# A change to a kernel

A Trainium2 kernel in Tile for eight cores. Each change is traced through the code before it is run; then its result is given, and at the end why.

## The inputs

From the reference program:

~~~python
D_MODEL = 1024
BATCH = 1
SEQ = 256
DEPTH = 2
CHUNK = 64
Q_BLOCK = 128
RMS_EPS = 1e-6
LRU_WIDTH = D_MODEL // 2
LRU_BLOCKS = 8
LRU_BLOCK_DIM = LRU_WIDTH // LRU_BLOCKS
CONV_WIDTH = 4
LRU_C = 8.0
MLSTM_WIDTH = D_MODEL // 2
MLSTM_HEADS = 4
MLSTM_HEAD_DIM = MLSTM_WIDTH // MLSTM_HEADS
AB_IN_COLS = 2 * LRU_WIDTH + 4 * MLSTM_WIDTH + 2 * MLSTM_HEADS
AB_OUT_WIDTH = LRU_WIDTH + MLSTM_WIDTH
DIFF_HEADS = 8
DIFF_V_DIM = D_MODEL // DIFF_HEADS
DIFF_QK_DIM = DIFF_V_DIM // 2
DIFF_WIDTH = DIFF_HEADS * DIFF_V_DIM
N_GROUPS = 4
EXPERTS_PER_GROUP = 8
N_EXPERTS = N_GROUPS * EXPERTS_PER_GROUP
TOP_K = 2
EXPERT_FF = D_MODEL // 2
N_AB_LAYERS = (DEPTH + 1) // 2
N_DIFF_LAYERS = DEPTH // 2
kernel_name = 'chunk_causal_hybrid_rglru_mlstm_diffattn_hmoe'
~~~

The reference program's inputs, by name, type and shape, before any split over the cores:

~~~text
x: bfloat16 [1, 256, 1024]
norm_mix_g: bfloat16 [2, 1024]
norm_ffn_g: bfloat16 [2, 1024]
ab_w_in: bfloat16 [1, 1024, 3080]
ab_w_out: bfloat16 [1, 1024, 1024]
lru_conv_w: bfloat16 [1, 4, 512]
lru_conv_b: bfloat16 [1, 512]
lru_w_r: bfloat16 [1, 8, 64, 64]
lru_b_r: bfloat16 [1, 512]
lru_w_i: bfloat16 [1, 8, 64, 64]
lru_b_i: bfloat16 [1, 512]
lru_lambda: bfloat16 [1, 512]
mlstm_b_i: bfloat16 [1, 4]
mlstm_b_f: bfloat16 [1, 4]
mlstm_norm_g: bfloat16 [1, 4, 128]
diff_w_qkv: bfloat16 [1, 1024, 3072]
diff_w_o: bfloat16 [1, 1024, 1024]
diff_lambda_q1: bfloat16 [1, 64]
diff_lambda_k1: bfloat16 [1, 64]
diff_lambda_q2: bfloat16 [1, 64]
diff_lambda_k2: bfloat16 [1, 64]
diff_norm_g: bfloat16 [1, 8, 128]
moe_w_group: bfloat16 [2, 1024, 4]
moe_b_group: bfloat16 [2, 4]
moe_w_expert: bfloat16 [2, 1024, 32]
moe_b_expert: bfloat16 [2, 32]
moe_w_up: bfloat16 [2, 32, 1024, 1024]
moe_w_down: bfloat16 [2, 32, 512, 1024]
final_norm_g: bfloat16 [1024]
~~~

## The kernel

This version passes the check below.

~~~python
import math
import numpy as np
import ml_dtypes
import concourse.bass as bass
from concourse import mybir
BF = mybir.dt.bfloat16
HF = mybir.dt.float16
F32 = mybir.dt.float32
I32 = mybir.dt.int32
AF = mybir.ActivationFunctionType
ALU = mybir.AluOpType
AX = mybir.AxisListType
G8 = [list(range(8))]
EPS = 1e-6
BIG = 1e30
CAP = 48
DEPTH = 5
N0, N1, N2, N3, N4, N5 = 19, 6, 30, 5, 15, 6
X3 = ("core_a", "core_b", "hbm")
X2 = ("core_a", "core_b")
def input_shard_spec():
    return {
        "ab_w_out": (None, None, X3),
        "lru_conv_w": (None, None, X3),
        "lru_conv_b": (None, X3),
        "lru_w_r": (None, X3, None, None),
        "lru_b_r": (None, X3),
        "lru_w_i": (None, X3, None, None),
        "lru_b_i": (None, X3),
        "lru_lambda": (None, X3),
        "mlstm_b_i": (None, X2),
        "mlstm_b_f": (None, X2),
        "mlstm_norm_g": (None, X2, "hbm"),
        "diff_w_o": (None, None, X3),
        "diff_norm_g": (None, X3, None),
        "moe_w_up": (None, X3, None, None),
        "moe_w_down": (None, X3, None, None),
        "final_norm_g": (X3,),
    }
SHARE = {
    "xt": "b0", "o": "b0", "xn": "b1", "xg": "b1", "xnT": "b2", "ot": "b2", "ysn": "b2",
    "w_qkv": "w_all", "w_o": "w_out", "r6": "r3", "junk": "yall", "junk2": "rc",
    "t_ri": "f0", "sl0": "f0", "xap": "f1", "sl1": "f1", "th": "f2", "sl2": "f2", "av": "f3", "sl3": "f3",
    "s2": "f4", "dg": "f4", "ux": "f5", "hs": "f6", "xc": "f7", "rbc": "f7",
    "gel": "f8", "sx0": "f9", "ga": "f9", "sx1": "fa", "g2": "fa", "hqs0": "hq", "hqs1": "hq",
    "h0own": "ha", "hmoe0": "ha", "hmoe1": "ha", "hmix0": "hb", "hmix1": "hb",
    "wT": "g0", "pr0": "g0", "pT": "g1", "pr1": "g1", "qT": "g2", "q1": "g2", "kT": "g3", "k1": "g3",
    "sx2": "f9", "sx3": "fa",
}
def _consts():
    p = np.arange(128)[:, None]
    f = np.arange(128)[None, :]
    ident = (p == f).astype(np.float32)
    tri = (p <= f).astype(np.float32)
    ones = np.ones((128, 128), np.float32)
    mneg = np.where(p > f, -BIG, 0.0).astype(np.float32)
    iota = np.broadcast_to(np.arange(1, 65, dtype=np.float32), (128, 64))
    cb = np.concatenate([ident, tri, ones, mneg, iota], 1).astype(ml_dtypes.bfloat16)
    t = np.arange(256)
    dist = np.abs(t[:, None] - t[None, :]).astype(np.float32)
    allowed = (t[None, :] // 64) <= (t[:, None] // 64)
    bias = []
    for h in range(8):
        b = np.where(allowed, -(2.0 ** -(h + 1)) * dist, -BIG)
        bias.append(np.concatenate([b[0:128, 0:128], b[128:256, :]], 1))
    ab = np.stack(bias).astype(ml_dtypes.bfloat16)
    return cb, ab
def kernel(tc, ins, outs):
    nc = tc.nc
    out = outs[0]
    from contextlib import ExitStack
    with ExitStack() as es:
        sp = es.enter_context(tc.sbuf_pool(name="sb", bufs=1))
        wp = es.enter_context(tc.sbuf_pool(name="wts", bufs=5))
        pp = es.enter_context(tc.psum_pool(name="ps", bufs=4))
        ET = mybir.EngineType
        with tc.manual_schedule(engines={ET.PE, ET.Activation, ET.DVE, ET.SP}):
            _body(tc, nc, ins, out, sp, wp, pp)
def _body(tc, nc, ins, out, sp, wp, pp):
    def T(shape, dt, name, tag=None):
        tag = tag or name
        return sp.tile(shape, dt, name=name, tag=SHARE.get(tag, tag))
    def ps(dt=F32, tag="psb"):
        n = 512 if dt == F32 else 1024
        return pp.tile([128, n], dt, name=tag, tag=tag)
    def py(dt=F32):
        return ps(dt, "psy")
    ET = mybir.EngineType
    mm = nc.tensor.matmul
    act = nc.scalar.activation
    V = nc.vector
    ts, tt_, stt = V.tensor_scalar, V.tensor_tensor, V.scalar_tensor_tensor
    cbn, abn = _consts()
    cbd = nc.inline_tensor(cbn, name="constb")
    abd = nc.inline_tensor(abn, name="attbias")
    pid = nc.sync.partition_id()
    pidv = V.partition_id()
    hd = pid // 2
    act_set = nc.scalar.preload_act_table_set
    LNEXP, EXPT, SILU = "natural_log_exp_and_others", "exp_and_others", "silu_and_others"
    sq_ = nc.sync.dma_start
    gq = nc.gpsimd.dma_start
    aq = nc.scalar.dma_start
    cb = T([128, 576], BF, name="cb")
    ident, tri, ones, mneg, iota = (
        cb[:, 0:128], cb[:, 128:256], cb[:, 256:384], cb[:, 384:512], cb[:, 512:512 + CAP])
    iota64 = cb[:, 512:576]
    xt = T([128, 2, 1024], BF, name="xt")
    for a in range(2):
        sq_(out=xt[:, a, :], in_=ins["x"][0, a * 128:a * 128 + 128, :])
    rowa = T([32, 128], BF, name="rowa")
    aq(out=cb[:], in_=cbd[:, :])
    aq(out=rowa[0:16, :], in_=ins["norm_mix_g"].rearrange("l (k p) -> (l k) p", p=128))
    aq(out=rowa[16:32, :], in_=ins["norm_ffn_g"].rearrange("l (k p) -> (l k) p", p=128))
    act_set(LNEXP)
    w_in = ins["ab_w_in"][0].rearrange("(k p) c -> p k c", p=128)
    w_in6 = w_in[:, :, 0:3072].rearrange("p k (s c) -> p k s c", c=512)
    w_all = T([128, 8 * 584], BF, name="w_all")
    w_qk = w_all[:, 0:2048].rearrange("p (k s c) -> p k s c", k=8, s=2)
    w_ag = w_all[:, 2048:3072].rearrange("p (k s c) -> p k s c", k=8, s=2)
    w_vo = w_all[:, 3072:4672].rearrange("p (k c) -> p k c", k=8)
    sq_(out=w_ag[:, :, 0, :], in_=w_in6[:, :, 0, bass.ds(pid * 64, 64)])
    sq_(out=w_vo[:, :, 192:200], in_=w_in[:, :, 3072:3080])
    sq_(out=w_vo[:, :, 0:64], in_=w_in6[:, :, 4, bass.ds(pid * 64, 64)])
    sq_(out=w_vo[:, :, 128:192], in_=w_in6[:, :, 4, bass.ds(hd * 128 + 64 - (pid % 2) * 64, 64)])
    sq_(out=w_vo[:, :, 64:128], in_=w_in6[:, :, 5, bass.ds(pid * 64, 64)])
    sq_(out=w_ag[:, :, 1, :], in_=w_in6[:, :, 1, bass.ds(pid * 64, 64)])
    for s in range(2):
        sq_(out=w_qk[:, :, s, :], in_=w_in6[:, :, 2 + s, bass.ds(hd * 128, 128)])
    rows = T([9, 128], BF, name="rows")
    for r, n, k in ((4, "lru_conv_w", 4), (0, "lru_conv_b", 1), (1, "lru_lambda", 1), (2, "lru_b_r", 1),
                    (3, "lru_b_i", 1)):
        src = ins[n][0] if k == 4 else ins[n][0:1, :]
        gq(out=rows[r:r + k, :].rearrange("r (u c) -> r u c", u=2),
           in_=src.unsqueeze(1).to_broadcast([k, 2, 64]))
    gq(out=rows[8:9, :], in_=ins["diff_norm_g"][0])
    mb = T([128, 2], BF, name="mb")
    gq(out=mb[:, 0:1], in_=ins["mlstm_b_i"][0].partition_broadcast(128))
    gq(out=mb[:, 1:2], in_=ins["mlstm_b_f"][0].partition_broadcast(128))
    w_ri = T([128, 2, 64], BF, name="w_ri")
    for u in range(2):
        gq(out=w_ri[64 * u:64 * u + 64, 0, :], in_=ins["lru_w_r"][0, 0])
        gq(out=w_ri[64 * u:64 * u + 64, 1, :], in_=ins["lru_w_i"][0, 0])
    mg_row = T([128, 64], BF, name="mg_row")
    gq(out=mg_row[:], in_=ins["mlstm_norm_g"][0, 0].partition_broadcast(128))
    rb = T([128, 2, 36], BF, name="rb")
    gq(out=rb[:, :, 0:4], in_=ins["moe_b_group"].rearrange("l c -> (l c)").partition_broadcast(128).rearrange(
        "p (l c) -> p l c", l=2))
    gq(out=rb[:, :, 4:36], in_=ins["moe_b_expert"].rearrange("l c -> (l c)").partition_broadcast(128).rearrange(
        "p (l c) -> p l c", l=2))
    lq = T([128, 4, 64], BF, name="lq")
    for i, n in enumerate(["diff_lambda_q1", "diff_lambda_k1", "diff_lambda_q2", "diff_lambda_k2"]):
        gq(out=lq[:, i, :], in_=ins[n][0].partition_broadcast(128))
    fg = T([128, 128], BF, name="fg")
    gq(out=fg[:], in_=ins["final_norm_g"][0:128].partition_broadcast(128))
    xo = T([128, 2, 128], BF, name="xo")
    wr = T([128, 2, 36], BF, name="wr")
    sq_(out=wr[:, :, 0:4], in_=ins["moe_w_group"][:, bass.ds(pid * 128, 128), :].rearrange("l p c -> p l c"))
    sq_(out=wr[:, :, 4:36], in_=ins["moe_w_expert"][:, bass.ds(pid * 128, 128), :].rearrange("l p c -> p l c"))
    w_out = T([128, 8, 128], BF, name="w_out")
    wo_v = ins["ab_w_out"][0].rearrange("(s r p) d -> s p r d", s=2, p=64)
    for s in range(2):
        sq_(out=w_out[64 * s:64 * s + 64, :, :], in_=wo_v[s])
    abias = T([128, 384], BF, name="abias")
    wup, wdn = {}, {}
    paced = []
    def after(i, j):
        tc.add_manual_dep(i.ins, j.ins.name, mybir.DependencyInfo(
            mybir.DependencyClass.Sync, mybir.DependencyReason.DATA), reason="pace")
    def pload(dst, src):
        i = nc.sync.dma_start(out=dst, in_=src)
        if len(paced) >= DEPTH:
            after(i, paced[-DEPTH])
        paced.append(i)
        return i
    def load_pair(l, q):
        es = (2 * q, 2 * q + 1)
        for e in es:
            wup[l, e] = wp.tile([128, 8, 1024], BF, name="wup", tag="wup")
            wdn[l, e] = wp.tile([128, 4, 1024], BF, name="wdn", tag="wdn")
            u = ins["moe_w_up"][l, e].rearrange("(k p) f -> p k f", p=128)
            for k in range(8):
                yield pload(wup[l, e][:, k, :], u[:, k, :])
        for k in range(4):
            for e in es:
                d = ins["moe_w_down"][l, e].rearrange("(k p) f -> p k f", p=128)
                c = slice(k * 256, k * 256 + 256)
                yield pload(wdn[l, e][:, :, c], d[:, :, c])
    w_qkv = []
    def load_all():
        yield from load_pair(0, 0)
        yield from load_pair(0, 1)
        w_qkv.append(T([128, 8, 3, 128], BF, name="w_qkv"))
        yield pload(abias[:], abd[bass.ds(pid, 1)].rearrange("o p k -> (o p) k"))
        wq_v = ins["diff_w_qkv"][0].rearrange("(k p) (s c) -> p k s c", p=128, c=1024)
        for s in range(3):
            for k in range(0, 8, 4):
                yield pload(w_qkv[0][:, k:k + 4, s, :], wq_v[:, k:k + 4, s, bass.ds(pid * 128, 128)])
        w_o = T([128, 8, 128], BF, name="w_o")
        w_qkv.append(w_o)
        yield pload(w_o[:], ins["diff_w_o"][0].rearrange("(r p) d -> p r d", p=128))
        yield from load_pair(1, 0)
        yield from load_pair(1, 1)
    loads = load_all()
    def stream(n, gate=None):
        for m, i in zip(range(n), loads):
            if m == 0 and gate is not None:
                after(i, gate)
    stream(N0)
    def warm(n, w=512, src=None):
        p = ps()
        for _ in range(n):
            mm(p[:, 0:w], lhsT=ident, rhs=cb[:, 0:w] if src is None else src, start=True, stop=True)
    one_c = T([128, 1], F32, name="one_c")
    V.memset(one_c[:], 1.0)
    eps_c = T([128, 1], F32, name="eps_c")
    V.memset(eps_c[:], EPS)
    zr = T([1, 256], F32, name="zr")
    V.memset(zr[:], 0.0)
    xap = T([128, 131], F32, name="xap")
    V.memset(xap[0:64, 0:3], 0.0)
    v1 = T([128, 2, 129], HF, name="v1")
    V.memset(v1[:, :, 128:129], 1.0)
    hts = [T([128, 4, 64], BF, name=f"ht{e}") for e in range(4)]
    for e in range(4):
        V.memset(hts[e][:], 0.0)
    PG = T([128, 2, 4, 64], HF, name="PG")
    V.memset(PG[:], 0.0)
    identh = T([128, 128], HF, name="identh")
    V.tensor_copy(identh[:], ident)
    ssx = T([128, 2], F32, name="ssx")
    junk = T([128, 1024], BF, name="junk")
    junk2 = T([128, 1024], BF, name="junk2")
    rsx = T([128, 2], F32, name="rsx")
    xn = T([128, 2, 1024], HF, name="xn")
    act(junk[:], xt[:, 0, :], AF.Square, accum_out=ssx[:, 0:1])
    stt(junk2[:], xt[:, 1, :], 1.0, xt[:, 1, :], ALU.mult, ALU.mult, accum_out=ssx[:, 1:2])
    def rstd(dst, src, n):
        act(dst, src, AF.Ln, bias=eps_c[:], scale=1.0 / n)
        act(dst, dst, AF.Exp, scale=-0.5)
    warm(6)
    rstd(rsx[:], ssx[:], 1024)
    for a in range(2):
        ts(xn[:, a, :], xt[:, a, :], rsx[:, a:a + 1], None, ALU.mult)
    V.tensor_copy(xo[:], xt[:, :, bass.ds(pidv * 128, 128)])
    gT = T([128, 32], F32, name="gT")
    p = ps(BF)
    nc.tensor.transpose(p[:, 0:32], rowa[:], ident[0:32, 0:32])
    act(gT[:], p[:, 0:32], AF.Copy)
    cf = T([128, 384], F32, name="cf")
    act(cf[:], cb[:, 0:384], AF.Copy)
    identf, trif, onesf = cf[:, 0:128], cf[:, 128:256], cf[:, 256:384]
    xnT = T([128, 8, 256], HF, name="xnT")
    ptr = [py(HF), py(HF)]
    for a in range(2):
        for k in range(8):
            nc.tensor.transpose(ptr[k // 4][:, (k % 4) * 256 + a * 128:(k % 4) * 256 + a * 128 + 128],
                                xn[:, a, k * 128:k * 128 + 128], identh)
    for k in range(8):
        src = ptr[k // 4][:, (k % 4) * 256:(k % 4) * 256 + 256]
        if k % 2 == 0:
            act(xnT[:, k, :], src, AF.Copy, scale=gT[:, k:k + 1])
        else:
            ts(xnT[:, k, :], src, gT[:, k:k + 1], None, ALU.mult)
    pf = T([128, 9], F32, name="pf")
    p = ps(BF)
    nc.tensor.transpose(p[:, 0:9], rows[:], ident[0:9, 0:9])
    V.tensor_copy(pf[:], p[:, 0:9])
    lsl = T([128, 4], F32, name="lsl")
    ts(lsl[:, 0:1], pf[:, 1:2], 0.0, None, ALU.min)
    stt(lsl[:, 1:2], lsl[:, 0:1], 2.0, pf[:, 1:2], ALU.mult, ALU.subtract)
    act(lsl[:, 2:3], lsl[:, 1:2], AF.Exp)
    act(lsl[:, 2:3], lsl[:, 2:3], AF.Ln, bias=one_c[:])
    tt_(lsl[:, 3:4], lsl[:, 0:1], lsl[:, 2:3], ALU.subtract)
    l4 = T([128, 1], F32, name="l4")
    ts(l4[:], lsl[:, 3:4], 4.0, None, ALU.mult)
    hb = T([128, 2], F32, name="hb")
    ts(hb[:], pf[:, 2:4], 0.5, None, ALU.mult)
    p_xa, p_xa2, p_ga, p_ga2 = py(), py(), ps(), ps()
    for k in range(8):
        mm(p_xa[0:64, 3:131], lhsT=w_ag[:, k, 0, :], rhs=xnT[:, k, 0:128], start=k == 0, stop=k == 7)
        mm(p_xa2[64:128, 0:131], lhsT=w_ag[:, k, 0, :], rhs=xnT[:, k, 125:256], start=k == 0, stop=k == 7)
    p_vo = py()
    for a in range(2):
        for k in range(8):
            mm(p_vo[:, a * 256:a * 256 + 200], lhsT=xnT[:, k, a * 128:a * 128 + 128], rhs=w_vo[:, k, :],
               start=k == 0, stop=k == 7)
    for k in range(8):
        mm(p_ga[0:64, 0:128], lhsT=w_ag[:, k, 1, :], rhs=xnT[:, k, 0:128], start=k == 0, stop=k == 7)
        mm(p_ga2[64:128, 0:128], lhsT=w_ag[:, k, 1, :], rhs=xnT[:, k, 128:256], start=k == 0, stop=k == 7)
    V.tensor_copy(xap[0:64, 3:131], p_xa[0:64, 3:131])
    act(xap[64:128, 0:131], p_xa2[64:128, 0:131], AF.Copy)
    xc = T([128, 128], F32, name="xc")
    ts(xc[:], xap[:, 3:131], pf[:, 7:8], pf[:, 0:1], ALU.mult, ALU.add)
    stt(xc[:], xap[:, 0:128], pf[:, 4:5], xc[:], ALU.mult, ALU.add)
    stt(xc[:], xap[:, 1:129], pf[:, 5:6], xc[:], ALU.mult, ALU.add)
    gv = p_vo[:].rearrange("p (a c) -> p a c", a=2)
    if2 = T([128, 2, 2], F32, name="if2")
    g8 = T([128, 2, 8], F32, name="g8")
    V.tensor_copy(g8[:], gv[:, :, 192:200])
    stt(xc[:], xap[:, 2:130], pf[:, 6:7], xc[:], ALU.mult, ALU.add)
    hdv = pidv // 2
    for s in range(2):
        tt_(if2[:, :, s:s + 1], g8[:, :, bass.ds(hdv + 4 * s, 1)],
            mb[:, s:s + 1].unsqueeze(1).to_broadcast([128, 2, 1]), ALU.add)
    fm = T([128, 2], F32, name="fm")
    fp = T([128, 2], F32, name="fp")
    ts(fm[:], if2[:, :, 1], 0.0, None, ALU.min)
    stt(fp[:], fm[:], 2.0, if2[:, :, 1], ALU.mult, ALU.subtract)
    xcb = T([128, 128], HF, name="xcb")
    V.tensor_copy(xcb[:], xc[:])
    act(fp[:], fp[:], AF.Exp)
    act(fp[:], fp[:], AF.Ln, bias=one_c[:])
    act_set(EXPT)
    lf = T([128, 2], F32, name="lf")
    tt_(lf[:], fm[:], fp[:], ALU.subtract)
    p_ri, p_ri2 = py(), py()
    for g in range(2):
        mm(p_ri[0:64, g * 128:g * 128 + 128], lhsT=w_ri[0:64, g, :], rhs=xcb[0:64, :], start=True, stop=True)
        mm(p_ri2[64:128, g * 128:g * 128 + 128], lhsT=w_ri[64:128, g, :], rhs=xcb[64:128, :], start=True, stop=True)
    p_c = ps()
    mm(p_c[:, 0:2], lhsT=trif, rhs=lf[:], start=True, stop=False)
    mm(p_c[:, 1:2], lhsT=onesf, rhs=lf[:, 0:1], start=False, stop=True)
    ga = T([128, 128], F32, name="ga")
    act(ga[0:64, :], p_ga[0:64, 0:128], AF.Copy)
    act(ga[64:128, :], p_ga2[64:128, 0:128], AF.Copy)
    t_ri = T([128, 256], F32, name="t_ri")
    th = T([128, 128], F32, name="th")
    av = T([128, 128], F32, name="av")
    t_o = T([128, 2, 64], F32, name="t_o")
    g2 = T([128, 128], F32, name="g2")
    gel = T([128, 128], F32, name="gel")
    def ri_act(g):
        for u, pr_ in ((0, p_ri), (64, p_ri2)):
            act(t_ri[u:u + 64, g * 128:g * 128 + 128], pr_[u:u + 64, g * 128:g * 128 + 128], AF.Tanh,
                bias=hb[u:u + 64, g:g + 1], scale=0.5)
    ri_act(0)
    act(av[:], t_ri[:, 0:128], AF.Exp, bias=l4[:], scale=l4[:])
    act(th[:], t_ri[:, 0:128], AF.Tanh, bias=l4[:], scale=l4[:])
    ri_act(1)
    p_qk = py()
    for s in range(2):
        for k in range(8):
            mm(p_qk[:, s * 256:s * 256 + 256], lhsT=w_qk[:, k, s, :], rhs=xnT[:, k, :],
               start=k == 0, stop=k == 7)
    nG = T([128, 2], F32, name="nG")
    tt_(nG[:], p_c[:, 0:2], if2[:, :, 0], ALU.subtract)
    p_r = ps()
    for a in range(2):
        mm(p_r[0:1, a * 128:a * 128 + 128], lhsT=nG[:, a:a + 1], rhs=identf, start=True, stop=True)
    Bc = T([128, 2], F32, name="Bc")
    V.tensor_copy(Bc[:], p_c[:, 0:2])
    Gc = T([128, 2], F32, name="Gc")
    ts(Gc[:], nG[:], -1.0, None, ALU.mult)
    tt_(g2[:], ga[:], ga[:], ALU.mult)
    ts(g2[:], g2[:], 0.044715, 1.0, ALU.mult, ALU.add)
    tt_(g2[:], g2[:], ga[:], ALU.mult)
    act(g2[:], g2[:], AF.Tanh, scale=0.7978845608028654)
    act(t_o[:], gv[:, :, 64:128], AF.Tanh, scale=0.5)
    act_set(LNEXP)
    s2 = T([128, 128], F32, name="s2")
    ux = T([128, 128], F32, name="ux")
    ncm = T([1, 256], F32, name="ncm")
    tt_(s2[:], av[:], av[:], ALU.mult)
    V.tensor_tensor_scan(ncm[:], p_r[0:1, 0:256], zr[:], 0.0, ALU.min, ALU.min)
    p_d, p_d1, p_c2 = ps(), ps(), ps()
    mm(p_d[:, 0:256], lhsT=onesf[0:1, :], rhs=ncm[:], start=True, stop=False)
    mm(p_d[:, 0:128], lhsT=ident, rhs=mneg, start=False, stop=True)
    mm(p_d1[:, 0:128], lhsT=onesf[0:1, :], rhs=ncm[:, 128:256], start=True, stop=False)
    mm(p_d1[:, 0:128], lhsT=ident, rhs=mneg, start=False, stop=True)
    for a in range(2):
        mm(p_c2[:, a:a + 1], lhsT=ncm[:, a * 128:a * 128 + 128], rhs=onesf[0:1, 0:1], start=True, stop=True)
    stt(s2[:], s2[:], 1.0, th[:], ALU.add, ALU.mult)
    qT = T([128, 256], HF, name="qT")
    kT = T([128, 256], HF, name="kT")
    ts(s2[:], s2[:], -1.0, 1e-18, ALU.mult, ALU.max)
    V.tensor_copy(kT[:], p_qk[:, 256:512])
    act(qT[:], p_qk[:, 0:256], AF.Copy, scale=128.0 ** -0.5)
    act(s2[:], s2[:], AF.Ln)
    act(s2[:], s2[:], AF.Exp, scale=0.5)
    stt(ux[:], t_ri[:, 128:256], 1.0, xc[:], ALU.add, ALU.mult)
    stt(ux[:], ux[:], 0.25, s2[:], ALU.mult, ALU.mult)
    wT = T([128, 384], F32, name="wT")
    act(wT[:, 0:256], p_d[:, 0:256], AF.Exp, bias=Gc[:, 0:1])
    act(wT[:, 256:384], p_d1[:, 0:128], AF.Exp, bias=Gc[:, 1:2])
    fl = T([128, 2], F32, name="fl")
    tt_(fl[:], p_c2[:, 0:2], Bc[:], ALU.subtract)
    p_s = ps()
    mm(p_s[:, 0:256], lhsT=kT[:, 0:128], rhs=qT[:], start=True, stop=True)
    mm(p_s[:, 256:384], lhsT=kT[:, 128:256], rhs=qT[:, 128:256], start=True, stop=True)
    ts(fl[:], fl[:], 40.0, None, ALU.min)
    hs = T([128, 128], F32, name="hs")
    V.tensor_tensor_scan(hs[0:64, :], av[0:64, :], ux[0:64, :], 0.0, ALU.mult, ALU.add)
    act(fl[:], fl[:], AF.Exp)
    act(v1[:, :, 0:64], gv[:, :, 0:64], AF.Copy)
    act(v1[:, :, 64:128], gv[:, :, 128:192], AF.Copy)
    pT = T([128, 384], HF, name="pT")
    tt_(pT[:], wT[:], p_s[:, 0:384], ALU.mult)
    cy = T([128, 1], F32, name="cy")
    V.tensor_copy(cy[64:128, :], hs[0:64, 127:128])
    p_n = py()
    mm(p_n[:, 0:129], lhsT=pT[:, 0:128], rhs=v1[:, 0, :], start=True, stop=True)
    mm(p_n[:, 256:385], lhsT=pT[:, 128:256], rhs=v1[:, 0, :], start=True, stop=False)
    mm(p_n[:, 256:385], lhsT=pT[:, 256:384], rhs=v1[:, 1, :], start=False, stop=True)
    pn3 = p_n[:].rearrange("p (a c) -> p a c", a=2)
    V.tensor_tensor_scan(hs[64:128, :], av[64:128, :], ux[64:128, :], cy[64:128, :], ALU.mult, ALU.add)
    sqm = T([128, 128], F32, name="sqm")
    ssn = T([128, 2], F32, name="ssn")
    dn = T([128, 2], F32, name="dn")
    V.tensor_copy(dn[:], pn3[:, :, 128])
    for a in range(2):
        act(sqm[:], p_n[:, a * 256:a * 256 + 128], AF.Square, accum_out=ssn[:, a:a + 1])
    stt(gel[:], g2[:], 1.0, ga[:], ALU.add, ALU.mult)
    stt(dn[:], dn[:], -1.0, dn[:], ALU.mult, ALU.max)
    og = T([128, 2, 64], F32, name="og")
    ts(og[:], t_o[:], 1.0, 0.5, ALU.add, ALU.mult)
    tt_(dn[:], dn[:], fl[:], ALU.max)
    tt_(og[:], og[:], mg_row[:].unsqueeze(1).to_broadcast([128, 2, 64]), ALU.mult)
    stt(dn[:], dn[:], EPS, dn[:], ALU.mult, ALU.mult)
    yT = T([128, 256], HF, name="yT0")
    tt_(yT[0:64, 0:128], hs[0:64, :], gel[0:64, :], ALU.mult)
    stt(dn[:], ssn[:], 1.0 / 128, dn[:], ALU.mult, ALU.add)
    tt_(yT[0:64, 128:256], hs[64:128, :], gel[64:128, :], ALU.mult)
    ts(dn[:], dn[:], 1e-18, None, ALU.max)
    act(dn[:], dn[:], AF.Ln)
    act(dn[:], dn[:], AF.Exp, scale=-0.5)
    yb = T([128, 2, 64], HF, name="yb")
    for a in range(2):
        stt(yb[:, a, :], p_n[:, a * 256:a * 256 + 64], dn[:, a:a + 1], og[:, a, :], ALU.mult, ALU.mult)
    hown = T([128, 256], F32, name="h0own")
    p = ps(BF)
    for a in range(2):
        nc.tensor.transpose(p[:, a * 128:a * 128 + 128], xo[:, a, :], ident)
    act(hown[:], p[:, 0:256], AF.Copy)
    p_y = ps(HF)
    for a in range(2):
        nc.tensor.transpose(p_y[0:64, a * 128:a * 128 + 128], yb[:, a, :], identh)
    stream(N1, act(yT[64:128, :], p_y[0:64, 0:256], AF.Copy))
    g_own = T([128, 3], F32, name="g_own")
    wrf = T([128, 2, 36], F32, name="wrf")
    for l in range(2):
        V.tensor_copy(g_own[:, l:l + 1], gT[:, bass.ds(pidv + (16 + 8 * l), 1)])
    V.tensor_copy(g_own[:, 2:3], gT[:, bass.ds(pidv + 8, 1)])
    for l in range(2):
        ts(wrf[:, l, :], wr[:, l, :], g_own[:, l:l + 1], None, ALU.mult)
    def gather(dst, src, pat, nm):
        with tc.collective(replica_groups=G8, shared_outs=[dst], sems=1, stream=nm) as cc:
            (r,) = cc.sems
            inc = cc.remote_dma_broadcast_einops(dst, src, remote_sem=r, repeat=pat)
            cc.wait_inc(r, inc, acquire=[dst])
    def alltoall(dst, src, nm):
        with tc.collective(replica_groups=G8, shared_outs=[dst], sems=1, stream=nm) as cc:
            (r,) = cc.sems
            inc = cc.remote_dma_broadcast_einops(dst, src, remote_sem=r, rearrange="R p S f -> S p R f")
            cc.wait_inc(r, inc, acquire=[dst])
    def out_proj(l, yT, w, hprev):
        yall = T([128, 8, 256], HF, name=f"yall{l}", tag="yall")
        gather(yall[:], yT[:], "R p f -> S p R f", f"y{l}")
        warm((6, 2)[l])
        if l == 1:
            warm(28, 64)
        p = ps()
        for r in range(8):
            mm(p[:, 0:256], lhsT=w[:, r, :], rhs=yall[:, r, :], start=r == 0, stop=r == 7)
        h = T([128, 256], F32, name=f"hmix{l}")
        for a in range(2):
            c = slice(a * 128, a * 128 + 128)
            tt_(h[:, c], p[:, c], hprev[:, c], ALU.add)
        return h
    def more_rounds(l, cnt, pos, gto, rcb, ysn):
        n = nc.values_load(cnt[0:1, 0:1], min_val=0, max_val=256)
        with tc.If(n > CAP):
            iow = T([128, 64], F32, name=f"iow{l}", tag="iow")
            ts(iow[:], iota64, float(CAP - 64), None, ALU.add)
            with tc.For_i(0, (256 - CAP + 63) // 64, 1):
                ts(iow[:], iow[:], 64.0, None, ALU.add)
                P = T([128, 2, 4, 64], HF, name=f"Pm{l}", tag="P")
                xg = T([128, 8, 256], HF, name=f"xgm{l}", tag="xg")
                S = T([128, 2, 256], HF, name=f"Sm{l}", tag="S")
                o = T([128, 2, 1024], BF, name=f"om{l}", tag="o")
                for a in range(2):
                    for e in range(4):
                        i = a * 4 + e
                        ts(P[:, a, e, :], iow[:], pos[:, i:i + 1], None, ALU.is_equal)
                        ts(PG[:, a, e, :], iow[:], pos[:, i:i + 1], gto[:, a, e:e + 1], ALU.is_equal, ALU.mult)
                for k in range(8):
                    p = ps()
                    for a in range(2):
                        mm(p[:, 0:256], lhsT=rcb[:, k, a * 128:a * 128 + 128],
                           rhs=P[:, a].rearrange("p e c -> p (e c)"), start=a == 0, stop=a == 1)
                    V.tensor_copy(xg[:, k, :], p[:, 0:256])
                p = ps(HF)
                for q in range(2):
                    for a in range(2):
                        nc.tensor.transpose(p[:, q * 256 + a * 128:q * 256 + a * 128 + 128],
                                            PG[:, a, 2 * q:2 * q + 2, :].rearrange("p e c -> p (e c)"), identh)
                V.tensor_copy(S[:].rearrange("p q t -> p (q t)"), p[:, 0:512])
                for q in range(2):
                    pgu = [ps(), ps()]
                    for j in range(2):
                        e = 2 * q + j
                        for hf in range(2):
                            for k in range(8):
                                mm(pgu[hf][64 * j:64 * j + 64, :], lhsT=xg[:, k, e * 64:e * 64 + 64],
                                   rhs=wup[l, e][:, k, hf * 512:hf * 512 + 512], start=k == 0, stop=k == 7)
                    htk = T([128, 512], BF, name=f"htk{l}{q}", tag="pr1")
                    for hf in range(2):
                        c = slice(hf * 256, hf * 256 + 256)
                        sl = T([128, 256], F32, name=f"slm{l}{q}{hf}", tag=f"sl{hf}")
                        act(sl[:], pgu[0][:, c], AF.Silu)
                        tt_(htk[:, c], sl[:], pgu[1][:, c], ALU.mult)
                    p = ps(BF)
                    for k in range(4):
                        nc.tensor.transpose(p[:, k * 128:k * 128 + 128], htk[:, k * 128:k * 128 + 128], ident)
                    htT = T([128, 4, 128], BF, name=f"htT{l}{q}", tag="q1")
                    V.tensor_copy(htT[:].rearrange("p k c -> p (k c)"), p[:, 0:512])
                    for hf in range(2):
                        p = ps()
                        for j in range(2):
                            for k in range(4):
                                mm(p[64 * j:64 * j + 64, :], lhsT=htT[:, k, 64 * j:64 * j + 64],
                                   rhs=wdn[l, 2 * q + j][:, k, hf * 512:hf * 512 + 512],
                                   start=k == 0, stop=k == 3)
                        V.tensor_copy(o[:, q, hf * 512:hf * 512 + 512], p[:])
                for d in range(8):
                    p = ps()
                    for q in range(2):
                        mm(p[:, 0:256], lhsT=o[:, q, d * 128:d * 128 + 128], rhs=S[:, q, :],
                           start=q == 0, stop=q == 1)
                    tt_(ysn[:, d, :], ysn[:, d, :], p[:, 0:256], ALU.add)
            V.memset(PG[:, :, :, CAP:64], 0.0)
    def moe(l, h):
        snd = T([128, 202], F32, name=f"snd{l}", tag="snd")
        hq = T([128, 256], F32, name=f"hq{l}", tag="hq")
        hgb = T([128, 256], HF, name=f"hgb{l}", tag="hgb")
        p = ps(HF)
        p2 = ps()
        act(hq[:], h[:], AF.Square)
        ts(hgb[:], h[:], g_own[:, l:l + 1], None, ALU.mult)
        for a in range(2):
            mm(p2[:, a * 36:a * 36 + 36], lhsT=h[:, a * 128:a * 128 + 128], rhs=wrf[:, l, :],
               start=True, stop=True)
        for a in range(2):
            nc.tensor.transpose(p[:, a * 128:a * 128 + 128], hgb[:, a * 128:a * 128 + 128], identh)
        for a in range(2):
            mm(p2[:, 72 + a:73 + a], lhsT=hq[:, a * 128:a * 128 + 128], rhs=onesf[:, 0:1],
               start=True, stop=True)
        act(snd[:, 0:128].bitcast(HF), p[:, 0:256], AF.Copy)
        last = V.tensor_copy(snd[:, 128:202], p2[:, 0:74])
        stream((N2, 99)[l], last)
        rc = T([128, 8, 202], F32, name=f"rc{l}", tag="rc")
        gather(rc[:], snd[:], "R p f -> S p R f", f"h{l}")
        rcb = rc[:, :, 0:128].bitcast(HF)
        if l == 0:
            warm(24)
        else:
            warm(9)
            warm(5, src=rcb[:, 0:2, :])
        L = T([128, 2, 36], F32, name=f"L{l}")
        ssl = T([128, 2], F32, name=f"ssl{l}")
        V.tensor_reduce(ssl[:], rc[:, :, 200:202].rearrange("p r f -> p f r"), AX.X, ALU.add)
        V.tensor_reduce(L[:].rearrange("p a f -> p (a f)"),
                        rc[:, :, 128:200].rearrange("p r f -> p f r"), AX.X, ALU.add)
        rs = T([128, 2], F32, name=f"rs{l}")
        rstd(rs[:], ssl[:], 1024)
        act(rcb[:, :, 0:128], rcb[:, :, 0:128], AF.Copy, scale=rs[:, 0:1])
        nc.gpsimd.tensor_scalar(rcb[:, :, 128:256], rcb[:, :, 128:256], rs[:, 1:2], None, ALU.mult)
        lg = T([128, 2, 36], F32, name=f"lg{l}")
        for a in range(2):
            stt(lg[:, a, :], L[:, a, 0:36], rs[:, a:a + 1], rb[:, l, :], ALU.mult, ALU.add)
        gm = T([128, 2], F32, name=f"gm{l}")
        V.tensor_reduce(gm[:], lg[:, :, 0:4], AX.X, ALU.max)
        gmb = gm[:].unsqueeze(2).to_broadcast([128, 2, 4])
        lt = T([128, 2, 4], F32, name=f"lt{l}")
        gd = T([128, 2, 4], F32, name=f"gd{l}")
        tt_(lt[:], lg[:, :, 0:4], gmb, ALU.is_lt)
        tt_(gd[:], lg[:, :, 0:4], gmb, ALU.subtract)
        ge = T([128, 2, 4], F32, name=f"ge{l}")
        act(ge[:], gd[:], AF.Exp)
        em = T([128, 2, 32], F32, name=f"em{l}")
        stt(em[:].rearrange("p a (g e) -> p a g e", g=4), lt[:].unsqueeze(3).to_broadcast([128, 2, 4, 8]), -BIG,
            lg[:, :, 4:36].rearrange("p a (g e) -> p a g e", g=4), ALU.mult, ALU.add)
        mx = T([128, 2, 8], F32, name=f"mx{l}")
        for a in range(2):
            V.max(out=mx[:, a, :], in_=em[:, a, :])
        emo = em[:, :, bass.ds(pidv * 4, 4)]
        mko = T([128, 2, 4], BF, name=f"mko{l}")
        tt_(mko[:], emo, mx[:, :, 1:2].to_broadcast([128, 2, 4]), ALU.is_ge)
        p = ps()
        mm(p[:, 0:8], lhsT=tri, rhs=mko[:].rearrange("p a e -> p (a e)"), start=True, stop=False)
        mm(p[:, 4:8], lhsT=ones, rhs=mko[:, 0, :], start=False, stop=True)
        ed = T([128, 2, 5], F32, name=f"ed{l}")
        tt_(ed[:, :, 0:4], emo, mx[:, :, 0:1].to_broadcast([128, 2, 4]), ALU.subtract)
        tt_(ed[:, :, 4:5], mx[:, :, 1:2], mx[:, :, 0:1], ALU.subtract)
        pos = T([128, 8], F32, name=f"pos{l}")
        tt_(pos[:], p[:, 0:8], mko[:].rearrange("p a e -> p (a e)"), ALU.mult)
        if l == 0:
            warm(2)
        act(ed[:], ed[:], AF.Exp)
        act_set(SILU)
        P = T([128, 2, 4, CAP], HF, name=f"P{l}", tag="P")
        def place(a):
            tt_(P[:, a], iota.unsqueeze(1).to_broadcast([128, 4, CAP]),
                pos[:, a * 4:a * 4 + 4].unsqueeze(2).to_broadcast([128, 4, CAP]), ALU.is_equal)
        for a in range(2):
            place(a)
        xg = T([128, 8, 4 * CAP], HF, name=f"xg{l}", tag="xg")
        W4 = 4 * CAP
        pg = [py() for _ in range(4)]
        for a in range(2):
            for kk in range(4):
                for k2 in range(2):
                    mm(pg[kk][:, k2 * W4:k2 * W4 + W4], lhsT=rcb[:, 2 * kk + k2, a * 128:a * 128 + 128],
                       rhs=P[:, a].rearrange("p e c -> p (e c)"), start=a + k2 == 0, stop=a + k2 == 2)
        for kk in range(4):
            p = pg[kk]
            dst = xg[:, 2 * kk:2 * kk + 2, :].rearrange("p k c -> p (k c)")
            if kk % 2 == 0:
                act(dst, p[:, 0:2 * W4], AF.Copy)
            else:
                V.tensor_copy(dst, p[:, 0:2 * W4])
        pcnt = ps()
        for a in range(2):
            mm(pcnt[0:1, 0:4], lhsT=ones[:, 0:1], rhs=mko[:, a, :], start=a == 0, stop=a == 1)
        cnt = T([1, 1], I32, name=f"cnt{l}")
        V.tensor_reduce(cnt[:], pcnt[0:1, 0:4], AX.X, ALU.max)
        gs = T([128, 2], F32, name=f"gs{l}")
        V.tensor_reduce(gs[:], ge[:], AX.X, ALU.add)
        es_ = T([128, 2], F32, name=f"es{l}")
        stt(es_[:], ed[:, :, 4], 1.0, gs[:], ALU.add, ALU.mult)
        V.reciprocal(es_[:], es_[:])
        gto = T([128, 2, 4], F32, name=f"gto{l}")
        tt_(gto[:], ed[:, :, 0:4], mko[:], ALU.mult)
        tt_(gto[:], gto[:], es_[:].unsqueeze(2).to_broadcast([128, 2, 4]), ALU.mult)
        for a in range(2):
            tt_(PG[:, a, :, 0:CAP], P[:, a], gto[:, a].unsqueeze(2).to_broadcast([128, 4, CAP]), ALU.mult)
        S = T([128, 2, 256], HF, name=f"S{l}", tag="S")
        o = T([128, 2, 1024], BF, name=f"o{l}", tag="o")
        yps = [py() for _ in range(4)]
        def y_evac(b):
            dst = ysn[:, 2 * b:2 * b + 2, :].rearrange("p a t -> p (a t)")
            if b % 2 == 0:
                return act(dst, yps[b][:], AF.Copy)
            return V.tensor_copy(dst, yps[b][:])
        def scatter(q, b):
            for d in (2 * b, 2 * b + 1):
                mm(yps[d // 2][:, (d % 2) * 256:(d % 2) * 256 + 256], lhsT=o[:, q, d * 128:d * 128 + 128],
                   rhs=S[:, q, :], start=q + d % 2 == 0, stop=q + d % 2 == 2)
        def last_block():
            pd = [ps(), ps()]
            for u in range(2):
                c = slice(768 + u * 128, 896 + u * 128)
                for k in range(4):
                    for j in range(2):
                        mm(pd[u][64 * j:64 * j + 64, 0:128], lhsT=hts[2 + j][:, k, :],
                           rhs=wdn[l, 2 + j][:, k, c], start=k == 0, stop=k == 3)
                if u == 0:
                    act(o[:, 1, c], pd[u][:, 0:128], AF.Copy)
                else:
                    V.tensor_copy(o[:, 1, c], pd[u][:, 0:128])
            y7 = ps()
            mm(y7[:, 0:256], lhsT=o[:, 0, 896:1024], rhs=S[:, 0, :], start=True, stop=False)
            mm(yps[3][:, 0:256], lhsT=o[:, 1, 768:896], rhs=S[:, 1, :], start=False, stop=True)
            mm(y7[:, 0:256], lhsT=o[:, 1, 896:1024], rhs=S[:, 1, :], start=False, stop=True)
            act(ysn[:, 6, :], yps[3][:, 0:256], AF.Copy)
            return V.tensor_copy(ysn[:, 7, :], y7[:, 0:256])
        for q in range(2):
            for e in (2 * q, 2 * q + 1):
                p = ps()
                for k in range(8):
                    for f in range(8):
                        mm(p[:, f * CAP:f * CAP + CAP], lhsT=wup[l, e][:, k, f * 128:f * 128 + 128],
                           rhs=xg[:, k, e * CAP:e * CAP + CAP], start=k + f == 0, stop=k + f == 14)
                n = 4 * CAP
                sl = T([128, n], F32, name=f"sl{l}{e}", tag=f"sl{e}")
                act(sl[:], p[:, 0:n], AF.Silu)
                tt_(hts[e][:, :, 0:CAP], sl[:].rearrange("p (a c) -> p a c", a=4),
                    p[:, n:2 * n].rearrange("p (a c) -> p a c", a=4), ALU.mult)
                if e == 1:
                    pS = ps(HF)
                    for q2 in range(2):
                        for a in range(2):
                            nc.tensor.transpose(pS[:, q2 * 256 + a * 128:q2 * 256 + a * 128 + 128],
                                                PG[:, a, 2 * q2:2 * q2 + 2, :].rearrange("p e c -> p (e c)"), identh)
                    V.tensor_copy(S[:].rearrange("p q t -> p (q t)"), pS[:, 0:512])
            if q == 1:
                for b in range(3):
                    scatter(0, b)
                mm(yps[3][:, 0:256], lhsT=o[:, 0, 768:896], rhs=S[:, 0, :], start=True, stop=False)
                ysn = T([128, 8, 256], BF, name=f"ysn{l}", tag="ysn")
            for b in range(4):
                c = slice(b * 256, b * 256 + 256)
                if q == 1 and b == 3:
                    scatter(1, 2)
                    y_evac(2)
                    last = last_block()
                    break
                pd = ps()
                for k in range(4):
                    for j in range(2):
                        mm(pd[64 * j:64 * j + 64, 0:256], lhsT=hts[2 * q + j][:, k, :],
                           rhs=wdn[l, 2 * q + j][:, k, c], start=k == 0, stop=k == 3)
                if b % 2 == 0:
                    act(o[:, q, c], pd[:, 0:256], AF.Copy)
                else:
                    V.tensor_copy(o[:, q, c], pd[:, 0:256])
                if q == 1 and b > 0:
                    scatter(1, b - 1)
                    y_evac(b - 1)
        if l == 0:
            stream(N3, last)
        p = [py(), py()]
        tok = [slice(0, 128), slice(128, 256)]
        for a in range(2):
            if l == 0:
                mm(p[a][:, 0:128], lhsT=identf, rhs=h[:, tok[a]], start=True, stop=False)
            else:
                mm(p[a][:, 0:128], lhsT=h[:, tok[a]], rhs=identf, start=True, stop=False)
        more_rounds(l, cnt, pos, gto, rcb, ysn)
        act_set(LNEXP)
        yrc = T([128, 8, 256], BF, name=f"yrc{l}", tag="yrc")
        alltoall(yrc[:], ysn[:], f"m{l}")
        for a in range(2):
            for r in range(8):
                if l == 0:
                    mm(p[a][:, 0:128], lhsT=ident, rhs=yrc[:, r, tok[a]], start=False, stop=r == 7)
                else:
                    mm(p[a][:, 0:128], lhsT=yrc[:, r, tok[a]], rhs=ident, start=False, stop=r == 7)
        return p
    h1 = out_proj(0, yT, w_out, hown)
    li = 0.8 - 0.6 * math.exp(-0.3)
    lam = T([128, 4], F32, name="lam")
    ljunk = T([128, 64], F32, name="ljunk")
    def lam_ops():
        for i in range(2):
            stt(ljunk[:], lq[:, 2 * i, :], 1.0, lq[:, 2 * i + 1, :], ALU.mult, ALU.mult,
                accum_out=lam[:, i:i + 1])
        act(lam[:, 0:2], lam[:, 0:2], AF.Exp)
        tt_(lam[:, 2:3], lam[:, 1:2], lam[:, 0:1], ALU.subtract)
        ts(lam[:, 3:4], lam[:, 2:3], -li, None, ALU.add)
    nlam = lam[:, 3:4]
    gdn = T([128, 1], F32, name="gdn")
    p_h2 = moe(0, h1)
    s3 = T([128, 130], F32, name="s3")
    hq = T([128, 256], F32, name="hqs0")
    p = ps()
    for a in range(2):
        c = slice(a * 128, a * 128 + 128)
        act(hq[:, c], p_h2[a][:, 0:128], AF.Square)
    for a in (0, 1):
        ts(s3[:, a * 64:a * 64 + 64].bitcast(HF), p_h2[a][:, 0:128], g_own[:, 2:3], None, ALU.mult)
    for a in range(2):
        mm(p[:, a:a + 1], lhsT=hq[:, a * 128:a * 128 + 128], rhs=onesf[:, 0:1], start=True, stop=True)
    stream(N4, V.tensor_copy(s3[:, 128:130], p[:, 0:2]))
    r3 = T([128, 8, 130], F32, name="r3")
    gather(r3[:], s3[:], "R p f -> S p R f", "a1")
    h2 = T([128, 256], F32, name="hmoe0")
    for a in range(2):
        act(h2[:, a * 128:a * 128 + 128], p_h2[a][:, 0:128], AF.Copy)
    lam_ops()
    ts(gdn[:], pf[:, 8:9], 1.0 - li, None, ALU.mult)
    warm(3)
    warm(40, 64)
    r3b = r3[:, :, 0:128].bitcast(HF)
    wq = w_qkv[0]
    p_q, p_k, p_b, p_v = py(), py(), ps(), ps()
    def qkv_mm(p, s):
        for r in range(8):
            mm(p[:, 0:256], lhsT=wq[:, r, s, :], rhs=r3b[:, r, 0:256], start=r == 0, stop=r == 7)
    def v_mm(a):
        for r in range(8):
            mm(p_v[:, a * 128:a * 128 + 128], lhsT=r3b[:, r, a * 128:a * 128 + 128], rhs=wq[:, r, 2, :],
               start=r == 0, stop=r == 7)
    qkv_mm(p_q, 0)
    ss3 = T([128, 2], F32, name="ss3")
    V.tensor_reduce(ss3[:], r3[:, :, 128:130].rearrange("p r f -> p f r"), AX.X, ALU.add)
    rs3 = T([128, 2], F32, name="rs3")
    rstd(rs3[:], ss3[:], 1024)
    dg = T([128, 256], F32, name="dg")
    for a in range(2):
        ts(dg[:, a * 128:a * 128 + 128], identf, rs3[:, a:a + 1], None, ALU.mult)
    mm(p_b[:, 0:256], lhsT=onesf, rhs=dg[:], start=True, stop=True)
    qkv_mm(p_k, 1)
    v_mm(0)
    rbc = T([128, 256], F32, name="rbc")
    V.tensor_copy(rbc[:], p_b[:, 0:256])
    q1 = T([128, 256], HF, name="q1")
    k1 = T([128, 256], HF, name="k1")
    vv = T([128, 2, 128], HF, name="vv")
    stt(q1[:], p_q[:, 0:256], 0.125, rbc[:], ALU.mult, ALU.mult)
    tt_(k1[:], p_k[:, 0:256], rbc[:], ALU.mult)
    def vv_evac(a):
        act(vv[:, a, :], p_v[:, a * 128:a * 128 + 128], AF.Copy, scale=rs3[:, a:a + 1])
    nm = T([128, 4], F32, name="nm")
    sm = T([128, 4], F32, name="sm")
    pr = [T([128, 384], HF, name=f"pr{c}") for c in range(2)]
    prT = [T([128, 384], HF, name=f"prT{c}") for c in range(2)]
    segs = [(0, 128), (128, 256)]
    psc = [py(), py()]
    def score_bias(a):
        off, n = segs[a]
        for c in range(2):
            mm(psc[c][:, off:off + n], lhsT=ident, rhs=abias[:, off:off + n], start=a == 0, stop=False)
    def scores(a):
        off, n = segs[a]
        for c in range(2):
            mm(psc[c][:, off:off + n], lhsT=q1[64 * c:64 * c + 64, a * 128:a * 128 + 128],
               rhs=k1[64 * c:64 * c + 64, 0:n], start=False, stop=a == 1)
    def exps(a):
        off, n = segs[a]
        for c in range(2):
            i = 2 * a + c
            V.tensor_reduce(nm[:, i:i + 1], psc[c][:, off:off + n], AX.X, ALU.max, negate=True)
            act(pr[c][:, off:off + n], psc[c][:, off:off + n], AF.Exp, bias=nm[:, i:i + 1],
                accum_out=sm[:, i:i + 1])
    def prob_t(a, c, p):
        for i in (0,) if a == 0 else (1, 2):
            nc.tensor.transpose(p[:, c * 384 + i * 128:c * 384 + i * 128 + 128],
                                pr[c][:, i * 128:i * 128 + 128], identh)
    tmp = T([128, 256], F32, name="dtmp")
    oo = T([128, 256], F32, name="oo")
    osq = T([128, 128], F32, name="osq")
    on = T([128, 256], HF, name="on")
    sso = T([128, 2], F32, name="sso")
    tok = [slice(0, 128), slice(128, 256)]
    def mix_scale(a):
        V.reciprocal(sm[:, 2 * a:2 * a + 2], sm[:, 2 * a:2 * a + 2])
        ts(sm[:, 2 * a + 1:2 * a + 2], sm[:, 2 * a + 1:2 * a + 2], nlam, None, ALU.mult)
    def mix(a, p_o):
        stt(oo[:, tok[a]], p_o[:, 0:128], sm[:, 2 * a:2 * a + 1], tmp[:, tok[a]], ALU.mult, ALU.add)
        stt(osq[:], oo[:, tok[a]], 1.0, oo[:, tok[a]], ALU.mult, ALU.mult, accum_out=sso[:, a:a + 1])
    for a in range(2):
        score_bias(a)
    for a in range(2):
        scores(a)
    v_mm(1)
    exps(0)
    vv_evac(0)
    pt0 = ps(HF)
    for c in range(2):
        prob_t(0, c, pt0)
    exps(1)
    for c in range(2):
        V.tensor_copy(prT[c][:, 0:128], pt0[:, c * 384:c * 384 + 128])
    po0 = py()
    for c in range(2):
        mm(po0[:, c * 128:c * 128 + 128], lhsT=prT[c][:, 0:128], rhs=vv[:, 0, :], start=True, stop=True)
    pt1 = ps(HF)
    for c in range(2):
        prob_t(1, c, pt1)
    vv_evac(1)
    mix_scale(0)
    V.tensor_copy(prT[0][:, 128:384], pt1[:, 128:384])
    act(tmp[:, tok[0]], po0[:, 128:256], AF.Copy, scale=sm[:, 1:2])
    V.tensor_copy(prT[1][:, 128:384], pt1[:, 512:768])
    mix_scale(1)
    mix(0, po0)
    po1 = py()
    for c in range(2):
        mm(po1[:, c * 128:c * 128 + 128], lhsT=prT[c][:, 128:256], rhs=vv[:, 0, :], start=True, stop=False)
        mm(po1[:, c * 128:c * 128 + 128], lhsT=prT[c][:, 256:384], rhs=vv[:, 1, :], start=False, stop=True)
    warm(4)
    act(tmp[:, tok[1]], po1[:, 128:256], AF.Copy, scale=sm[:, 3:4])
    mix(1, po1)
    rstd(sso[:], sso[:], 128)
    for a in range(2):
        ts(on[:, tok[a]], oo[:, tok[a]], sso[:, a:a + 1], None, ALU.mult)
    p = ps(HF)
    for a in range(2):
        nc.tensor.transpose(p[:, a * 128:a * 128 + 128], on[:, a * 128:a * 128 + 128], identh)
    yT1 = T([128, 256], HF, name="yT1")
    act(yT1[:, 0:128], p[:, 0:128], AF.Copy, scale=gdn[:])
    stream(N5, ts(yT1[:, 128:256], p[:, 128:256], gdn[:], None, ALU.mult))
    h3 = out_proj(1, yT1, w_qkv[1], h2)
    p_h4 = moe(1, h3)
    s6 = T([128, 130], F32, name="s6")
    hq = T([128, 256], F32, name="hqs1")
    for a in range(2):
        c = slice(a * 128, a * 128 + 128)
        act(hq[:, c], p_h4[a][:, 0:128], AF.Square, accum_out=s6[:, 128 + a:129 + a])
    for a in range(2):
        tt_(s6[:, a * 64:a * 64 + 64].bitcast(BF), p_h4[a][:, 0:128], fg[:], ALU.mult)
    r6 = T([128, 8, 130], F32, name="r6")
    gather(r6[:], s6[:], "R p f -> S p R f", "f")
    r6b = r6[:, :, 0:128].bitcast(BF)
    ss6 = T([128, 2], F32, name="ss6")
    V.tensor_reduce(ss6[:], r6[:, :, 128:130].rearrange("p r f -> p f r"), AX.X, ALU.add)
    rstd(ss6[:], ss6[:], 1024)
    ot = T([128, 2, 8, 128], BF, name="ot")
    for i in range(4):
        a, r = i // 2, slice(i % 2 * 4, i % 2 * 4 + 4)
        ts(ot[:, a, r], r6b[:, r, a * 128:a * 128 + 128], ss6[:, a:a + 1], None, ALU.mult)
        (nc.sync, nc.scalar)[i % 2].dma_start(
            out=out[0, a * 128:a * 128 + 128, i % 2 * 512:i % 2 * 512 + 512],
            in_=ot[:, a, r].rearrange("p r d -> p (r d)"))
~~~

## The check

Each version is built for the chip and then run in the instruction-level simulator with its race detector on. The run must end, and the outputs must be finite and agree with the reference within bounds. A version can fail by a data race, a semaphore race, a deadlock, NaN or inf, wrong values, a read of memory that it has not written, or a refusal by the build. The simulator fills memory that was never written with NaN and refuses most reads of bytes that still belong to an earlier tile. Tile gives a tile its slot at its first write; tiles of one tag take their slots in the order in which the code first writes them, while other ready work may be reordered; a deadlock over slots is found when the kernel is built. The race detector takes semaphore waits and drains, with what follows from them, as order. Queue order serves between TensorE's matmuls and transposes, except in the row-tile case below; on another engine it does not order a compute instruction's write after an earlier compute instruction's read, whatever the distance. It also counts as data races, when nothing orders them, two engines on one PSUM bank and 32-partition quadrant, reads included; two matmuls from different row tiles of one tiling mode into one bank and quadrant; and two Pool instructions in which different Q7 cores both read or both write the same 16 partitions, the cores being counted from each operand's start partition. A wait on an engine's compute instruction covers its earlier compute instructions. Most reads of SBUF or PSUM bytes last written under another tensor's name are refused, padding included.

## Change 1, to the kernel above

~~~diff
--- before.py
+++ after.py
@@ -555,7 +555,7 @@
             warm(24)
         else:
             warm(9)
-            warm(5, src=rcb[:, 0:2, :])
+            warm(5, src=rc[:, 0:4, 128:192].bitcast(HF))
         L = T([128, 2, 36], F32, name=f"L{l}")
         ssl = T([128, 2], F32, name=f"ssl{l}")
         V.tensor_reduce(ssl[:], rc[:, :, 200:202].rearrange("p r f -> p f r"), AX.X, ALU.add)
@@ -564,7 +564,8 @@
         rs = T([128, 2], F32, name=f"rs{l}")
         rstd(rs[:], ssl[:], 1024)
         act(rcb[:, :, 0:128], rcb[:, :, 0:128], AF.Copy, scale=rs[:, 0:1])
-        nc.gpsimd.tensor_scalar(rcb[:, :, 128:256], rcb[:, :, 128:256], rs[:, 1:2], None, ALU.mult)
+        nc.gpsimd.tensor_scalar(rcb[:, 2:8, 128:256], rcb[:, 2:8, 128:256], rs[:, 1:2], None, ALU.mult)
+        act(rcb[:, 0:2, 128:256], rcb[:, 0:2, 128:256], AF.Copy, scale=rs[:, 1:2])
         lg = T([128, 2, 36], F32, name=f"lg{l}")
         for a in range(2):
             stt(lg[:, a, :], L[:, a, 0:36], rs[:, a:a + 1], rb[:, l, :], ALU.mult, ALU.add)
~~~

### Trace

1. The diff, in order.
 - Hunk 1, layer 1 only: the five extra warm matmuls take `rc[:, 0:4, 128:192].bitcast(HF)` in place of `rcb[:, 0:2, :]`. This touches SBUF tile `rc` (tag "rc") and one "psb" PSUM tile.
 - Hunk 2, both layers: the Pool scaling of token half 1 shrinks to ranks 2:8, and a new ScalarE `act` scales ranks 0:2, columns 128:256. No tag, shape or semaphore is declared anew.

2. Shape of the new moving operand. `rc` is `[128, 8, 202]` F32. The slice 0:4, 128:192 is `[128, 4, 64]` F32, and as HF it is `[128, 4, 128]`, so 512 columns. `warm` has `w=512` and writes `p[:, 0:512]`, which is 2048 bytes or one bank. The old operand was `[128, 2, 256]`, also 512. The rank step is 202 words and partitions come from dim 0, so the access stays inside the tile. Shape and bank agree.

3. Who writes those bytes first? `gather(rc[:], snd[:], ...)` writes all 202 words per rank, with `acquire=[dst]`. On the sender, `last = V.tensor_copy(snd[:, 128:202], p2[:, 0:74])` fills words 128 to 201, and `p2` is written in columns 0:72 by the router matmuls and 72:74 by the sums. The bytes are therefore written, under the name `rc`, before the read.

4. What do those bytes mean as fp16? Words 0:128 are real fp16, made by `act(snd[:, 0:128].bitcast(HF), ...)`. Words 128:192 are not: they are F32 partial logits from `mm(p2[:, a*36:a*36+36], lhsT=h[...], rhs=wrf[:, l, :])`, with `h` and `wrf` both F32. The bitcast cuts each float in two.
 - High half: sign, 8 exponent bits, 7 mantissa bits. For a value near 0.5 the exponent is 126 = 01111110, and the five bits fp16 takes are 01111, which is finite.
 - Low half: mantissa bits 15..0. fp16 takes its exponent from bits 14..10, and a pattern of 11111 there is inf or NaN.
 Full-precision dot products over 128 rows leave those bits close to random, so about one in 32 hits. The operand holds 128 × 4 × 64 = 32,768 floats, giving roughly 1,000 non-finite fp16 elements on each core. Drawn data cannot plausibly avoid it.

5. What does the matmul do with them? `mm(p[:, 0:w], lhsT=ident, rhs=src, start=True, stop=True)` forms `ident.T @ rhs`. Each output sums 128 products, and 0 × NaN or 0 × inf is NaN, so one bad element spoils its whole output column in all 128 partitions. Each column of low halves has 128 chances, so nearly all 256 such columns come out NaN. All five matmuls repeat this.

6. Does the NaN reach a result? The warm tile `p` is never read. Later "psb" users open with `start=True`; for example `mm(p[:, 0:8], lhsT=tri, ..., start=True, ...)` overwrites its columns, and the following 4:8 matmul adds onto bits set by that write. The Trainium skill's PSUM page says a first matmul clears has_written over the bank and overwrites rather than adds. The readers take only columns written afresh, so final values stay clean. The NaN nevertheless exists as a matmul operand and result on the way, which the check's wording for NaN or inf covers.

7. Hunk 2, overlap. Pool handles `rcb[:, 2:8, 128:256]` and ScalarE handles `rcb[:, 0:2, 128:256]`. The union is ranks 0 to 7, the previous range, with no shared byte. Both read `rs[:, 1:2]`, written by `rstd` earlier. The earlier `act` on columns 0:128 is disjoint as well.

8. Are the readers still ordered? The `pg[kk]` matmuls read `rcb[:, 2*kk + k2, a*128:...]`: kk=0 takes ranks 0 and 1, now written by ScalarE for a=1; kk=1 takes ranks 2 and 3; kk=3 takes ranks 6 and 7, from Pool. Tile derives these read-after-write waits from tile accesses. The in-place operands are SBUF fp16 with a `[128, 1]` F32 scale, the same form as the preceding `act`. `AF.Copy` needs no particular table, since cheap functions sit in every set. Each element is scaled once.

9. Hunk 1, ordering. The warm reads of words 128:192 meet only reads, by `V.tensor_reduce(L...)`, and nothing rewrites those words in `moe`. No race arises in SBUF.

10. Weighing. The work split holds in values and order. The fault is reinterpreting F32 logits as fp16: NaN and inf enter the layer 1 warm matmuls on any schedule. Outputs would remain finite, so a pass depends on the check ignoring NaN in an unread PSUM tile. The forecast is a stop on non-finite values on the way.

Verdict before the run: it produces NaN or inf (chance of passing: 25 in 100).

### Result

The version produced NaN or inf.

~~~text
concourse.bass_interp.WorkerFailure: Worker process crashed during simulation: 2 (exit code 1), 4 (exit code 1), 5 (exit code 1), 6 (exit code 1), 7 (exit code 1), 8 (exit code 1)
Worker 2 raised bass_rust.NonfiniteError: rc1_1692 has 1059 nan elements, 1.61590576171875%
(The other workers' errors are in this exception's `raised`, and on stderr.)
~~~

## Trying a fix

Step 4 found it: `rc1_1692` is layer 1's `rc`, and 1059 NaN of the 128 × 4 × 128 = 65,536 elements is the stated 1.6159 %. A repair that keeps to words 128:192 needs finite 16-bit values from them; their upper halves, read as BF, supply 8 × 64 = 512 columns.

~~~diff
--- before.py
+++ after.py
@@ -556,5 +556,5 @@
         else:
             warm(9)
-            warm(5, src=rc[:, 0:4, 128:192].bitcast(HF))
+            warm(5, src=rc[:, :, 128:192].bitcast(BF).rearrange("p r (f t) -> p r f t", t=2)[:, :, :, 1])
         L = T([128, 2, 36], F32, name=f"L{l}")
         ssl = T([128, 2], F32, name=f"ssl{l}")
~~~

The upper half of a finite F32 is a finite bf16 with the same exponent, so the operand holds no NaN or inf. It still depends on the gather, avoids the scaled words, and fills 512 columns of one bank. New risk is the view: a stepped innermost dimension after a bitcast and split might be refused. Layer 0 already ran the split scaling, so a second hidden fault seems unlikely. Chance of passing: 88 in 100.

The patched version passed the check.

The pass confirms that finite bf16 upper halves are accepted as warm-up data; the patched version was not run on a chip. The patch cures the fault and keeps the whole change: the operand still avoids the scaled words, now spans all eight ranks, and steps over every low half. No other printed call gives `warm` a `src=`. The ScalarE and Pool split passed together with this line.

## Why change 1 failed

The message names the tensor and no instruction; its percentage fits the 65,536 fp16 elements of the new warm operand. A non-finite matmul operand stops the run, even when the product is never read. Before the change `src=rcb[:, 0:2, :]` was safe because words 0 to 127 are genuine fp16 from `act(snd[:, 0:128].bitcast(HF), ...)`.

On a chip only the checker objects: the warm tile is never read, and the later users of its bank open with `start=True`, which the Trainium skill's PSUM page says clears the bits and overwrites. This was not run there.

The trace in hindsight. The forecast was right, and step 4 decided it: "roughly 1,000 non-finite fp16 elements on each core" was close to what worker 2 reported.

One step is too narrow. Step 10 says "a pass depends on the check ignoring NaN in an unread PSUM tile"; the message stops on the SBUF operand, so ignoring PSUM would not have been enough. Step 6 had already said that the NaN exists as a matmul operand.

Step 5's "nearly all 256" holds: 1 − (31/32)^128 is about 98%, some 252 columns. The result settles the open doubt whether unused warm data is checked. By itself it does not settle the ScalarE and Pool split of steps 7 and 8 for layer 1. The patched version keeps that split in place, unchanged, in both layers, and its pass bears those steps out.

To carry over. When a matmul's operand, a warm-up's included, is moved to another slice through a bitcast, check which dtype the producer stored in those very words: full-precision F32 data read as fp16 gives about one non-finite value per 32 low halves, and the simulator stops even if the product is never read.
